# A change to a kernel

A Trainium2 kernel in raw Bass. Each change is traced through the code before it is run; then its result is given, and at the end why.

## The inputs

From the reference program:

~~~python
D_MODEL = 1024
BATCH = 1
SEQ = 512
DEPTH = 2
N_MIXERS = 2
MIX_WIDTH = D_MODEL
X_WIDTH = D_MODEL // 4
N_X_HEADS = 4
X_HEAD_DIM = X_WIDTH // N_X_HEADS
SEQ_MIX_WIDTH = MIX_WIDTH - X_WIDTH
LIN_HEAD_DIM = 128
N_LIN_HEADS = SEQ_MIX_WIDTH // LIN_HEAD_DIM
CONV_WIDTH = 4
CHUNK = 64
SB_HEAD_DIM = 64
N_SB_HEADS = SEQ_MIX_WIDTH // SB_HEAD_DIM
SB_BLOCK = 128
N_MEM = 256
D_FF = 4 * D_MODEL
EPS = 1e-6
N_A_LAYERS = (DEPTH + 1) // 2
N_B_LAYERS = DEPTH // 2
IN_A = 4 * SEQ_MIX_WIDTH + 2 * N_LIN_HEADS + X_WIDTH
IN_B = 3 * SEQ_MIX_WIDTH + X_WIDTH
DEPTH_2 = 1
HG_HEADS = 8
HG_DK = 128
HG_DV = D_MODEL // HG_HEADS
HG_KW = HG_HEADS * HG_DK
HG_VW = HG_HEADS * HG_DV
HG_CHUNK = 32
CONV_WIDTH_2 = D_MODEL
CONV_K = 31
IN_SIZES = (HG_KW, HG_KW, HG_VW, HG_VW, CONV_WIDTH_2, CONV_WIDTH_2, D_MODEL, D_MODEL)
IN_SPLITS = tuple(int(s) for s in np.cumsum(IN_SIZES)[:-1])
N_IN = sum(IN_SIZES)
PEER_HEADS = 8
PEER_NKEYS = 128
PEER_EXPERTS = PEER_NKEYS * PEER_NKEYS
def setup_inputs(seed=0):
    out = dict(first_inputs(seed))
    for name, value in second_inputs(seed + 1).items():
        if name != "x":
            out[name + "_2"] = value
    return out
def setup_inputs(seed=0):
    import zlib
    import numpy as np
    out = dict(_drawn_inputs(seed))
    spreads = {}
    factors = {'mem_norm': 3.521,
     'dt_bias_a': 8.0,
     'ada_b_2': 7.698,
     'norm1_g_2': 8.0,
     'lb_logits_2': 3.765,
     'hg_norm_g_2': 8.0,
     'conv_b_2': 64.0,
     'conv_ln_g_2': 64.0,
     'conv_ln_b_2': 64.0,
     'norm2_g_2': 40.023,
     'final_g_2': 7.812}
    for name, (base, spread) in spreads.items():
        noise = np.random.default_rng([zlib.crc32(name.encode()), seed]).standard_normal(out[name].shape)
        drawn = base * np.exp(spread * noise) if base else spread * noise
        out[name] = jnp.asarray(drawn.astype(out[name].dtype))
    for name, factor in factors.items():
        out[name] = (out[name] * factor).astype(out[name].dtype)
    return out
~~~

## The kernel

This version passes the check below. Parts that the changes do not touch are left out, as marked.

~~~python
from contextlib import ExitStack
import concourse.bass as bass
from concourse import mybir
F32 = mybir.dt.float32
F32R = mybir.dt.float32r
U32 = mybir.dt.uint32
ALU = mybir.AluOpType
ACT = mybir.ActivationFunctionType
AX_X = mybir.AxisListType.X
P = 128
SEQ = 512
D = 1024
DT = D // P
TT = SEQ // P
DEPTH = 2
XW = D // 4
XT = XW // P
XH = 4
XD = XW // XH
# ... lines 20 to 25 stand in the diff
NMEM = 256
FF = 4 * D
FT = FF // P
# ... lines 29 to 38 left out
UNIT_N = 256
# ... lines 40 to 63 left out
        self.sem, self.n, self.bank, self.use = sem, n, bank, use
# ... lines 65 to 67 left out
        self.slot, self.load, self.before = slot, load, before
        self.then, self.split, self.own, self.high, self.space = None, None, None, None, None
def build(nc, a, out):
    ctx = ExitStack()
    with ctx:
        def sb(name, shape, dt=F32):
            return ctx.enter_context(nc.sbuf_tensor(name, shape, dt))
        def sem(name):
            return ctx.enter_context(nc.semaphore(name))
# ... lines 77 to 80 left out
        H = sb("normed", [P, DT, SEQ])
        with nc.sbuf_tensor("split_branch", [P, DT, SEQ], F32R) as split_Y:
            pass
        Y = sb("branch", [P, DT, SEQ])
        ARENA = 24960
        with nc.sbuf_tensor("split_arena", [P, ARENA], F32R) as split_arena:
            pass
        arena = sb("arena", [P, ARENA])
        ident = sb("ident", [P, P])
        ones = sb("ones", [P, P])
        neg_ones = sb("neg_ones", [P, P])
        neg_tri = sb("neg_tri", [P, P])
        causal = sb("causal", [P, P])
# ... lines 94 to 100 left out
        c_col = sb("silu_c", [P, DT])
        lb = sb("lower_bound", [P, 2, DT])
        eps = sb("eps", [P, 1])
        tok = sb("token_scalars", [P, 6, TT * LH])
        memk = sb("mem_keys", [P, DEPTH, XT, NMEM])
# ... lines 106 to 112 stand in the diff
        at = 0
        for name, n in VROWS:
            voff[name] = at
# ... lines 116 to 119 left out
        def region(off, tiles, width=SEQ):
            return arena[:, off:off + tiles * width].rearrange("p (t n) -> p t n", n=width)
        landed = [sem(f"weights_landed{i}") for i in range(RING)]
        half_done = sem("half_unit_done")
        row_done = sem("row_summed")
        psum_full = sem("psum_full")
        bank_out = [sem(f"bank_read{i}") for i in range(8)]
# ... lines 127 to 130 left out
        act_chain = sem("act_step")
        dve_chain = sem("dve_step")
# ... lines 133 to 136 left out
        def aux(bank):
            count["aux"] += 1
            uses[bank] += 1
            return Tile(psum_full, count["aux"], bank, uses[bank])
        slot_units = [[] for _ in range(RING)]
        def unit(src, cols=UNIT_N, slot=None):
            slot = len(units) % RING if slot is None else slot
            held = slot_units[slot]
            u = Unit(len(units), src, cols, slot, len(held) + 1, held[-1] if held else None)
            held.append(u)
            units.append(u)
            return u
        def half_tile(u, half, bank):
            uses[bank] += 1
            return Tile(half_done, 2 * u.u + half + 1, bank, uses[bank])
# ... lines 152 to 155 left out
        ada_units, ada_tiles = [], []
# ... lines 157 to 176 left out
        def plan_memory(l, ada):
# ... lines 178 to 184 left out
            key_tiles.append([half_tile(uk, h, h) for h in range(2)])
            value_tiles.append([half_tile(uv, h, 2 + h) for h in range(2)])
# ... lines 187 to 198 stand in the diff
                u.split = split_halves[0]
                split_halves[0] += 2
# ... lines 201 to 239 left out
        for i in range(4 * LH):
            if i == 2 * LH:
                plan_memory(1, True)
            if i % 2 == 0:
# ... lines 244 to 253 stand in the diff
                elif what in ("turn0", "turn1"):
                    cross[0]["turn"][x].append(aux(7 if what == "turn0" else 4))
                elif what == "out":
# ... lines 257 to 476 left out
        gate_f = region(3 * LH * SEQ, LH)
        intra_f = region(4 * LH * SEQ, LH)
# ... lines 479 to 486 stand in the diff
        state = Y[:, 0:2, :].rearrange("p a (h e) -> p (a h) e", e=P)
        conv_pad = Y[:, :, :].rearrange("p a n -> p (a n)")[:, 0:4 * (SEQ + CONV_A - 1)].rearrange(
            "p (i n) -> p i n", i=4)
        prob_of = [x.rearrange("p a (b m) -> p (a b) m", m=NMEM) for x in (gate_f[:, 0:2, :], region(6 * LH * SEQ - 2 * SEQ, 2))]
        prob_t_of = [gate_f[:, 2:4, :], region(A_SMALL, 2)]
# ... lines 492 to 499 stand in the diff
        kdec_tok = tok[:, 3, :].rearrange("p (h n) -> p h n", n=TT)
        chunk_decay = tok[:, 4, :].rearrange("p (h n) -> p h n", n=TT)
        soft = sb("softmax_rows", [P, 4, TT])
        def split_region(off, tiles, width=SEQ):
            return split_arena[:, off:off + tiles * width].rearrange("p (t n) -> p t n", n=width)
# ... lines 505 to 539 left out
        mem_n = region(2 * LH * SEQ, DT, NMEM)
# ... lines 541 to 607 left out
        conv_ready = sem("conv_ready")
        silu_ready = sem("silu_ready")
        tap_copied = sem("conv_tile_copied")
# ... lines 611 to 617 stand in the diff
        hs_ready = sem("head_square_ready")
        hr_ready = sem("head_rstd_ready")
        hn_out = sem("head_norm_ready")
# ... lines 621 to 683 left out
        gates_act = sem("gate_logs_ready")
        tok_exp = sem("token_decay_ready")
        def full(eng, t):
            eng.wait_ge(t.sem, t.n)
        def have(eng, t):
            eng.wait_ge(bank_out[t.bank], t.use)
# ... lines 690 to 693 left out
        def free(pe, t):
            if t.use > 1:
                pe.wait_ge(bank_out[t.bank], t.use - 1)
        class Chain:
# ... lines 698 to 703 left out
            def link(self, ins):
                self.eng.wait_ge(self.s, self.mark(ins))
            def wait(self, n):
                self.eng.wait_ge(self.s, n)
        def bc_mid(ap, n):
            return ap.unsqueeze(1).to_broadcast([ap.shape[0], n, ap.shape[1]])
# ... lines 710 to 715 left out
        def blk(ap, n):
            return ap[:, n * P:(n + 1) * P]
# ... lines 718 to 794 left out
        def _(pool):
# ... lines 796 to 883 left out
            pool.wait_ge(half_done, 2 * (wide_units[-1].u + 1))
# ... lines 885 to 914 left out
            for r in range(NROW):
# ... lines 916 to 921 left out
                elif slot_of[r] >= 8:
                    pool.wait_ge(half_done, 2 * (rest_units[PH - 3].u + 1))
                elif slot_of[r] >= 6:
                    pool.wait_ge(half_done, 2 * (first_units[slot_of[r] - 4].u + 1))
# ... lines 926 to 929 left out
        def _(pe):
            nrm = [0]
            def norm_sum(t, width=SEQ, sq=None):
                i = nrm[0]
                nrm[0] += 1
                free(pe, t)
                for k in range(DT):
                    pe.wait_ge(sq_ready, DT * i + k + 1)
                    m = pe.matmul(psum[t.bank][:, 0:width], ones[:], sqb[:, k % 2, 0:width] if sq is None else sq[:, k, :],
                                  start=k == 0, stop=k == DT - 1)
                    if k == DT - 1:
                        m.then_inc(psum_full, 1)
# ... lines 942 to 957 stand in the diff
            def project(us, tiles, rhs, width=SEQ, ready=None):
                for j, u in enumerate(us):
                    pe.wait_ge(landed[u.slot], 16 * u.load)
                    for h in range(2):
                        product(u, h, tiles[2 * j + h], rhs, width, ready if j == 0 and h == 0 else None)
                    modulation(u.then)
            def product(u, h, t, rhs, width=SEQ, ready=None):
# ... lines 965 to 969 left out
                m.then_inc(half_done, 1)
            def modulation(u):
# ... lines 972 to 978 left out
                for h in range(2):
                    pe.matmul(psum[t.bank][:, c + h:c + h + 1], mod_part[u.layer][:, u.ada % 2, h * P:(h + 1) * P], ones[:, 0:1],
                              start=True, stop=True).then_inc(half_done, 1)
            pre = [0]
            def normed(k):
                pe.wait_ge(norm_out, DT * pre[0] + k + 1)
            def turn(t, parts):
                free(pe, t)
                at = 0
                for src in parts:
                    r, c = src.shape
                    m = pe.transpose(psum[t.bank][0:c, at:at + r], src, ident[0:r, 0:r])
                    at += r
                m.then_inc(psum_full, 1)
            def cross_scores(l, x):
                r = slice((x % 2) * XD, (x % 2) * XD + XD)
                for b in range(2):
# ... lines 996 to 1001 left out
                    m.then_inc(psum_full, 1)
# ... lines 1003 to 1005 left out
            def cross_value(l, x):
# ... lines 1007 to 1013 left out
                m.then_inc(psum_full, 1)
# ... lines 1015 to 1033 left out
            def split_product(u, h, w, t, a_hi, a_lo, ready=None, order=range(DT)):
# ... lines 1035 to 1038 left out
                m.then_inc(half_done, 1)
            def split_first(us, w, tiles, a_hi, a_lo, ready, order=range(DT), part=slice(0, DT)):
                for i, k in list(enumerate(order))[part]:
                    ready(i)
                    for j, t in enumerate(tiles):
# ... lines 1044 to 1049 left out
                        if i == DT - 1:
                            m.then_inc(half_done, 1)
# ... lines 1052 to 1061 left out
            def mlp(l):
# ... lines 1063 to 1066 left out
                def quarter(i, first):
# ... lines 1068 to 1075 left out
                    for k in range(DT):
                        pe.wait_ge(up_ready, i * QT + (FT * l + k + 1))
                        for h, t in enumerate(m["down_tiles"][0:2]):
# ... lines 1079 to 1081 left out
                            if k == DT - 1:
                                x.then_inc(half_done, 1)
# ... lines 1084 to 1089 left out
                    quarter(i, 0)
                total_sum(m["post"], H, 2)
            normed_x = [H[:, k, :] for k in range(DT)]
# ... lines 1093 to 1102 stand in the diff
                        m = pe.matmul(psum[t.bank][:, 0:XW], mem_n[:, k, n * P:(n + 1) * P], block_of(uv, k, 0, XW),
                                      start=k == 0, stop=k == DT - 1)
# ... lines 1105 to 1136 stand in the diff
                    free(pe, t)
                    pe.wait_ge(hs_ready, i + 1)
                    pe.matmul(psum[t.bank][:], ones[:], l2_sq[i % L2_GROUP], start=True, stop=True).then_inc(psum_full, 1)
            for t in memq_tiles[0]:
# ... lines 1141 to 1143 left out
            for i, t in enumerate(qkv_tiles):
                u = qkv_units[i // 2]
                if i == 2 * LH:
                    memory_keys(1)
                    memory_values(1)
                pe.wait_ge(split_ready, u.split + i % 2 + 1)
                free(pe, t)
                split_product(u, i % 2, column_w, t, high_in[0], each(split_H),
# ... lines 1152 to 1176 stand in the diff
                    for t, rhs in ((kk, k_f), (qk, q_f)):
                        free(pe, t)
                        for n in range(TT):
                            m = pe.matmul(blk(psum[t.bank], n), blk(k_f[:, h, :], n), blk(rhs[:, h, :], n), start=True,
# ... lines 1181 to 1187 stand in the diff
                        t = d["X"][lv][j]
                        free(pe, t)
                        pe.wait_ge(lvl_ready, (g * LEVELS + lv) * GH + j + 1)
                        for n in range(TT):
                            m = pe.matmul(blk(psum[t.bank], n), blk(B_t[j], n), blk(T_t[j], n) if lv else ident[:],
                                          start=True, stop=True)
                        m.then_inc(psum_full, 1)
                    if not lv:
                        continue
                    for j in range(GH):
# ... lines 1198 to 1202 left out
                        if lv < LEVELS - 1:
# ... lines 1204 to 1206 left out
                            m.then_inc(psum_full, 1)
                        for n in range(TT):
                            m = pe.matmul(blk(psum[t.bank], n), blk(X_t[j], n), blk(U_t[j], n), start=True, stop=True)
                        m.then_inc(psum_full, 1)
# ... lines 1211 to 1213 left out
                for j, h in enumerate(heads):
# ... lines 1215 to 1220 left out
                    m.then_inc(psum_full, 1)
# ... lines 1222 to 1226 left out
                    m.then_inc(psum_full, 1)
# ... lines 1228 to 1230 left out
            for n, st in enumerate(scan):
                for g in range(2):
                    if n:
# ... lines 1234 to 1239 left out
                        m.then_inc(psum_full, 1)
# ... lines 1241 to 1501 left out
            def first_half(j, h):
# ... lines 1503 to 1511 left out
                m.then_inc(half_done, 1)
            def first_head():
# ... lines 1514 to 1517 left out
                for k in range(DT):
                    normed(k)
                    for h, t in enumerate(first_tiles[0]):
                        m = pe.matmul(blk(psum[t.bank], 0), block_of(u, k, h * P), H[:, k, 0:P], start=k == 0, stop=k == DT - 1)
                        if k == DT - 1:
                            m.then_inc(half_done, 1)
# ... lines 1524 to 1537 left out
            for i in range(NGRP):
# ... lines 1539 to 1547 left out
                if i == gain_at:
                    for x, t in enumerate(gain_turns):
# ... lines 1550 to 1554 left out
                        m.then_inc(psum_full, 1)
                if i in x_turn_at:
                    n = x_turn_at[i]
                    for x, t in enumerate(x_turns[n]):
                        turn(t, [blk(X[:, 4 * x + j, :], n) for j in range(4)])
        @block.scalar
# ... lines 1561 to 1568 stand in the diff
            def norm_scale(t, src, ready, width=SEQ, sq=None):
                for k in range(DT):
                    ready(act, k)
                    if k >= 2 and sq is None:
# ... lines 1573 to 1578 left out
            def norm_factor(t, width=SEQ, scale=1.0 / D, i=0):
                full(act, t)
                act.activation(rstd[:, i, 0:width], psum[t.bank][:, 0:width], ACT.Ln, bias=eps[:, 0:1],
                               scale=scale).then_inc(bank_out[t.bank], 1)
                have(act, t)
                act.activation(rstd[:, i, 0:width], rstd[:, i, 0:width], ACT.Exp, scale=-0.5).then_inc(rstd_ready, 1)
            def head_scale(tiles, base, src, scale, ready=None, tail=None):
                def finish(i):
# ... lines 1587 to 1590 left out
                    act.activation(rstd[:, i % 2, :], psum[t.bank][:], ACT.Ln, bias=eps[:, 0:1],
                                   scale=scale).then_inc(bank_out[t.bank], 1)
                    have(act, t)
                    act.activation(rstd[:, i % 2, :], rstd[:, i % 2, :], ACT.Exp, scale=-0.5).then_inc(hr_ready, 1)
# ... lines 1595 to 1606 left out
            def take(t, dst, func=ACT.Copy, width=SEQ, rows=slice(0, P)):
                full(act, t)
                act.activation(dst, psum[t.bank][rows, 0:width], func).then_inc(bank_out[t.bank], 1)
            def cross_exp(l, x):
                for b in range(2):
                    t = cross[l]["sc"][x][b]
                    act.wait_ge(neg_max, 2 * (XH * l + x) + b + 1)
                    for n in range(2):
                        m = act.activation(prob_of[l][:, 2 * b + n, :], psum[t.bank][:, n * NMEM:(n + 1) * NMEM], ACT.Exp,
                                           bias=soft[:, 0, 2 * b + n:2 * b + n + 1], scale=XD ** -0.5,
                                           accum_out=soft[:, 1, 2 * b + n:2 * b + n + 1])
# ... lines 1618 to 1623 stand in the diff
            def high_half(u, h, w):
                hi, _ = [x.rearrange("p (k n) -> p k n", n=P) for x in w(u.split + h)]
                act.wait_ge(landed[u.slot], 16 * u.load)
                act.activation(hi, raw(u)[:, :, h * P:(h + 1) * P], ACT.Copy).then_inc(high_ready, 1)
# ... lines 1628 to 1637 left out
            def out_high(l, k):
                act.activation(high_in[l][k], mixed_in[k], ACT.Copy).then_inc(in_high, 1)
# ... lines 1640 to 1644 left out
            def mlp(l):
                m = mlps[l]
                for k in range(DT):
                    residual(act, k)
                    act.activation(in_hi[:, k, :], X[:, k, :], ACT.Identity, scale=vcol("norm_pre_mlp", DT * l + k)).then_inc(
                        in_high, 1)
                    act.activation(Y[:, k, :], X[:, k, :], ACT.Square).then_inc(sq_ready, 1)
                norm_factor(m["norm"])
                with act.Fori(0, QUARTERS) as i:
                    for j, t in enumerate(m["up_tiles"]):
# ... lines 1655 to 1657 left out
                        act.activation(hid_hi[:, j, :], sqb[:, j % 2, :], ACT.Copy).then_inc(hid_high, 1)
# ... lines 1659 to 1668 left out
            for k in range(DT):
                act.activation(mem_n[:, k, :], mem_f[:, k, :], ACT.Square).then_inc(sq_ready, 1)
            norm_factor(norms[1], NMEM, i=1)
            for k in range(DT):
                act.wait_ge(s_x[k // 4], 16)
                act.activation(H[:, k, :], X[:, k, :], ACT.Square).then_inc(sq_ready, 1)
# ... lines 1675 to 1687 left out
            for k in range(DT):
                act.wait_ge(norm_out, DT + k + 1)
                act.activation(high_in[0][k], H[:, k, :], ACT.Copy).then_inc(in_high, 1)
# ... lines 1691 to 1710 stand in the diff
                act.activation(qkv[i], psum[t.bank][:], ACT.Silu).then_inc(bank_out[t.bank], 1)
            def l2_squares(x):
# ... lines 1713 to 1717 left out
            def l2_factors(x):
                log_exp_table()
                for i in range(L2_GROUP * x, L2_GROUP * (x + 1)):
# ... lines 1721 to 1724 left out
                    act.activation(l2_rstd[i % L2_GROUP], psum[t.bank][:], ACT.Ln, bias=eps[:, 0:1]).then_inc(
                        bank_out[t.bank], 1)
                for i in range(L2_GROUP * x, L2_GROUP * (x + 1)):
                    have(act, l2_sums[i])
                    act.activation(l2_rstd[i % L2_GROUP], l2_rstd[i % L2_GROUP], ACT.Exp, scale=-0.5).then_inc(hr_ready, 1)
            for i, t in enumerate(qkv_tiles):
                if i == 2 * LH:
                    silu(i - 1)
                    take_keys(1)
                    column_high(i)
# ... lines 1735 to 1743 stand in the diff
                    if i >= 4:
                        act.wait_ge(conv_ready, i - 3)
                    act.activation(pad, psum[t.bank][:], ACT.Copy).then_inc(tap_copied, 1)
# ... lines 1747 to 1755 stand in the diff
                    silu(i - 1)
                if i + 3 < 4 * LH and not 2 * LH <= i + 3 < 2 * LH + 3:
# ... lines 1758 to 1766 left out
            for g, d in enumerate(delta):
                for j in range(GH):
                    gb = d["prep"][j][0]
                    full(act, gb)
                    act.activation(T_t[j], psum[gb.bank][:], ACT.Exp).then_inc(eg_ready, 1)
                    have(act, gb)
                    act.activation(kdec_tok[:, g * GH + j, :], kdec_tok[:, g * GH + j, :], ACT.Exp)
                    act.activation(U_t[j], U_t[j], ACT.Exp).then_inc(dexp_ready, 1)
# ... lines 1775 to 1782 left out
            for n, st in enumerate(scan):
                for g in range(2):
                    t = st["o"][g]
                    full(act, t)
                    act.activation(q_f[:, g * GH:(g + 1) * GH, n * P:(n + 1) * P], psum[t.bank][:, 0:GH * P].rearrange(
                        "p (h c) -> p h c", c=P), ACT.Copy).then_inc(bank_out[t.bank], 1)
# ... lines 1789 to 1802 left out
            for k in range(DT):
                residual(act, k)
                act.activation(split_Y[:, k, :], X[:, k, :], ACT.Identity, scale=vcol("norm_pre_mix", DT + k)).then_inc(
                    in_high, 1)
                act.activation(H[:, k, :], X[:, k, :], ACT.Square).then_inc(sq_ready, 1)
            norm_factor(norms[2])
            for k in range(DT):
                act.activation(H[:, k, :], X[:, k, :], ACT.Identity, scale=vcol("norm_pre_mix", DT + k)).then_inc(norm_out, 1)
            act.wait_ge(lb_exp, 1)
            act.activation(lb[:], lb[:], ACT.Exp).then_inc(lb_exp, 1)
            full(act, factor_turn)
            act.activation(rstd_tok[:], psum[factor_turn.bank][:, 0:TT], ACT.Copy).then_inc(bank_out[factor_turn.bank], 1)
# ... lines 1815 to 1818 left out
            for i, t in enumerate(sv_tiles):
                full(act, t)
                j, h = divmod(i, 2)
                for n in range(2):
                    m = act.activation(sv_tok[:, 2 * h + n, j * UNIT_N:(j + 1) * UNIT_N],
                                       psum[t.bank][:, n * UNIT_N:(n + 1) * UNIT_N], ACT.Identity,
                                       scale=rstd_tok[:, 2 * h + n:2 * h + n + 1])
# ... lines 1826 to 1895 left out
            for k, t in enumerate(zq_tiles):
                take(t, hq_f[:, k, :])
                if k == 2:
                    for x in range(DT):
                        act.wait_ge(scaled, x + 1)
                        act.activation(Y[:, x, :], Y[:, x, :], ACT.Silu, scale=vcol("conv_ln_g_2", x),
                                       bias=vcol("conv_ln_b_2", x)).then_inc(ln_out, 1)
# ... lines 1903 to 1910 left out
            def head_rms(h):
# ... lines 1912 to 1915 left out
                act.activation(head_rstd[h % 2], psum[t.bank][:], ACT.Ln, bias=eps[:, 0:1],
                               scale=1.0 / P).then_inc(bank_out[t.bank], 1)
# ... lines 1918 to 1967 left out
            def block_factor(t, cols):
                full(act, t)
                act.activation(last_rstd[:, cols], psum[t.bank][:, cols], ACT.Ln, bias=eps[:, 0:1],
                               scale=1.0 / D).then_inc(bank_out[t.bank], 1)
# ... lines 1972 to 2057 left out
        def _(dve):
# ... lines 2059 to 2061 left out
            def take(t, dst, width=SEQ, rows=slice(0, P)):
                full(dve, t)
                dve.tensor_copy(dst, psum[t.bank][rows, 0:width]).then_inc(bank_out[t.bank], 1)
# ... lines 2065 to 2071 left out
            def add_square(sq, k, last=DT - 2):
                if k == 0:
                    return
                dve.wait_ge(sq_ready, sq_seen[0] + k + 1)
                m = dve.tensor_tensor(sq[:, 0, :], sq[:, 0, :], sq[:, k, :], ALU.add)
                if k < last:
                    ch.link(m)
                else:
                    m.then_inc(sq_total, 1)
            def squares_done(n=1):
                sq_seen[0] += DT * n
# ... lines 2083 to 2097 left out
            def sum_modulation(u):
                if u.layer:
                    dve.wait_ge(landed[u.slot], 16 * u.load)
                    dve.tensor_tensor(raw(u), raw(u), bc_last(c_col[:], UNIT_N), ALU.mult).then_inc(mod_scaled, 1)
                dve.wait_ge(mod_scaled, u.ada + 1)
                if u.ada >= 2:
                    dve.wait_ge(half_done, 2 * (ada_units[u.ada - 2].u + 1))
                dve.tensor_reduce(mod_part[u.layer][:, u.ada % 2, :], raw(u).rearrange("p k n -> p n k"), AX_X,
                                  ALU.add).then_inc(mod_sum, 1)
# ... lines 2107 to 2112 left out
            def add_branch_split(post, pre, hi, lo, base, sq=Y):
# ... lines 2114 to 2116 left out
                for k in range(DT + 1):
# ... lines 2118 to 2124 left out
                    if k < DT:
                        ch.wait(marks[k])
                        dve.tensor_tensor(X[:, k, :], X[:, k, :], Y[:, k, :], ALU.add).then_inc(x_ready, 1)
# ... lines 2128 to 2130 left out
            def mlp(l):
# ... lines 2132 to 2134 left out
                def quarter(i, first, last):
# ... lines 2136 to 2147 left out
                    for k, t in enumerate(m["down_tiles"]):
                        dve.wait_ge(t.sem, i * 16 + t.n)
                        if first:
                            dve.tensor_copy(Y[:, k, :], psum[t.bank][:]).then_inc(bank_out[t.bank], 1)
                        else:
                            dve.tensor_tensor(Y[:, k, :], Y[:, k, :], psum[t.bank][:], ALU.add).then_inc(bank_out[t.bank], 1)
# ... lines 2154 to 2168 left out
            def cross_prob(l, x):
# ... lines 2170 to 2172 left out
                dve.tensor_tensor(prob_of[l], prob_of[l], bc_last(soft[:, 3, :], NMEM), ALU.mult).then_inc(prob_ready, 1)
# ... lines 2174 to 2176 left out
            def cross_step(l, what, x):
# ... lines 2178 to 2180 left out
                elif what == "turn1":
                    take(cross[l]["turn"][x][1], prob_t_of[l][:, 1, :])
                elif what == "out":
                    cross_take(l, x)
# ... lines 2185 to 2221 stand in the diff
                dve.wait_ge(tap_ready, i + 1)
                for j in range(CONV_A - 1):
                    m = dve.scalar_tensor_tensor(acc, conv_pad[:, i % 4, j:j + SEQ], vcol("conv_w_a", j * 3 * LH + i), acc,
                                                 ALU.mult, ALU.add)
                    if j < CONV_A - 2:
                        ch.link(m)
                    else:
                        m.then_inc(conv_ready, 1)
            def l2_scale(x):
                for i in range(L2_GROUP * x, L2_GROUP * (x + 1)):
# ... lines 2232 to 2246 stand in the diff
                    cross_step(0, what, x)
                    if what == "l2":
                        l2_scale(x)
            keep_modulation(0)
            for g, d in enumerate(delta):
                heads = range(g * GH, (g + 1) * GH)
                for j, h in enumerate(heads):
                    gb, kk, qk, bb = d["prep"][j]
# ... lines 2255 to 2261 left out
                    dve.tensor_tensor(kdec_tok[:, h, :], psum[gb.bank][:, P - 1::P], gc_tok[:, :, h],
                                      ALU.subtract).then_inc(bank_out[gb.bank], 1)
# ... lines 2264 to 2273 left out
                    dve.tensor_tensor(L_t[j], L_t[j], psum[bb.bank][:], ALU.mult).then_inc(bank_out[bb.bank], 1)
# ... lines 2275 to 2345 left out
            layer_ada = [u for u in ada_units if u.layer == 1]
            done_ada = 0
# ... lines 2348 to 2725 left out
def kernel(**inputs):
# ... lines 2727 to 2729 left out
    def partitions(w):
        return w.reshape(-1, P, w.shape[1]).transpose(1, 0, 2)
    def units_of(w):
        return np.concatenate([x.reshape(-1, UNIT_K, P, x.shape[1] // UNIT_N, UNIT_N).transpose(0, 3, 2, 1, 4).reshape(
            -1, P, UNIT_K * UNIT_N) for x in w])
    wa = inputs["w_in_a"][0]
    tables = {"peer_uv": np.concatenate([inputs["peer_u_2"][0], inputs["peer_v_2"][0]], axis=1),
# ... lines 2737 to 2743 stand in the diff
        tables[name] = units_of(inputs[name])
    nc = bacc.Bacc("TRN2", target_bir_lowering=False, num_devices=1)
# ... lines 2746 to 2753 left out
~~~

## The check

Each version is built for the chip and then run in the instruction-level simulator with its race detector on. The run must end, and the outputs must be finite and agree with the reference within bounds. A version can fail by a data race, a semaphore race, a deadlock, NaN or inf, wrong values, a read of memory that it has not written, or a refusal by the build. The simulator fills memory that was never written with NaN and refuses most reads of bytes that still belong to an earlier tile.

## Change 1, to the kernel above

~~~diff
--- before.py
+++ after.py
@@ -20,6 +20,7 @@
 MW = D - XW
 MT = MW // P
 LH = MW // P
+HC = 32 + LH
 SH = MW // 64
 SD = 64
 CONV_A = 4
@@ -106,7 +107,7 @@
         memv = sb("mem_values", [P, DEPTH, 2, XW])
         sqb = sb("squares", [P, 2, SEQ])
         rstd = sb("rstd", [P, 2, SEQ])
-        small6 = sb("head_scalars", [LH, 2])
+        small6 = sb("head_scalars", [P, 2])
         rstd_tok = sb("rstd_tokens", [P, TT])
         psum = [ctx.enter_context(nc.psum_tensor(f"bank{i}", [P, 512], F32)) for i in range(8)]
         voff = {}
@@ -187,12 +188,11 @@
         mem_sum = aux(4)
         plan_memory(0, False)
         norms = [aux(5), mem_sum]
+        head_unit = unit(a["w_head_a"], HC)
+        head_tile = half_tile(head_unit, 1, 6)
         uses_q = unit(a["w_mem_q_a"])
         memq_units = [[uses_q]]
         memq_tiles = [[half_tile(uses_q, h, h) for h in range(2)]]
-        head_unit = unit(a["w_head_a"], 2 * LH)
-        head_tile = half_tile(head_unit, 1, 6)
-        head_turn = aux(7)
         split_halves, own_halves, high_halves = [0], [0], [0]
         def split_units(us, high=False):
             for u in us:
@@ -244,10 +244,8 @@
                 qkv_units.append(unit(a["w_in_a"][i // 2]))
                 follow(qkv_units[-1])
             qkv_tiles.append(half_tile(qkv_units[-1], i % 2, i % 4))
-            if i == 0:
-                decay_sum, beta_turn = aux(7), aux(6)
-            elif i == 1:
-                decay_turn = aux(7)
+            if i == 1:
+                head_turn = aux(7)
             for what, x in beside(i):
                 if what == "scores":
                     cross[0]["sc"][x] += [aux(4), aux(6)]
@@ -479,8 +477,10 @@
         kdec_f = region(5 * LH * SEQ, LH)
         memq_f = region(6 * LH * SEQ, XT)
         A_SMALL = (6 * LH + XT) * SEQ
-        beta6 = arena[0:LH, A_SMALL:A_SMALL + SEQ]
-        gc6 = arena[0:LH, A_SMALL + SEQ:A_SMALL + 2 * SEQ]
+        head_rows = arena[:, A_SMALL:A_SMALL + SEQ]
+        beta6, gc6 = head_rows[0:LH], head_rows[HC - LH:HC]
+        soft6, decay6 = arena[HC - LH:HC, A_SMALL + SEQ:A_SMALL + 2 * SEQ], Y[HC - LH:HC, 6, :]
+        dt6, rate6 = [small6[HC - LH:HC, i:i + 1] for i in range(2)]
         spare = region(A_SMALL + 2 * SEQ, 8)
         pool512 = [Y[:, i, :] for i in range(8)] + [spare[:, i, :] for i in range(8)]
         L_t, B_t, T_t, U_t, X_t = [[pool512[5 * j + i] for j in range(GH)] for i in range(5)]
@@ -492,8 +492,6 @@
         l2_sq = [sqb[:, 0, :], sqb[:, 1, :], Y[:, 6, :]]
         l2_rstd = [rstd[:, 0, :], rstd[:, 1, :], Y[:, 7, :]]
         qkv = [region(0, 3 * LH)[:, i, :] for i in range(3 * LH)]
-        decay_in, decay_abs = tok[:, 5, :], tok[:, 3, :]
-        dt_row, decay_row = tok[:, 4, 0:LH], tok[:, 4, LH:2 * LH]
         beta_tok = tok[:, 0, :].rearrange("p (n h) -> p n h", h=LH)
         gc_tok = tok[:, 1, :].rearrange("p (n h) -> p n h", h=LH)
         bg_tok = tok[:, 2, :].rearrange("p (n h) -> p n h", h=LH)
@@ -611,7 +609,6 @@
         tap_ready = sem("conv_first_tap_ready")
         beta_ready = sem("beta_ready")
         rows_ready = sem("head_rows_ready")
-        head_in = sem("decay_input_ready")
         factors_ready = sem("l2_factor_ready")
         s_small = sem("head_scalars_landed")
         gates_ready = sem("gates_ready")
@@ -942,16 +939,16 @@
                     elif sq is None:
                         m.then_inc(sq_used, 1)
             sums = [0]
-            def total_sum(t, sq, alone=1):
+            def total_sum(t, sq, alone=1, width=SEQ):
                 i = nrm[0]
                 nrm[0] += 1
                 sums[0] += 1
                 free(pe, t)
                 pe.wait_ge(sq_total, sums[0])
-                pe.matmul(psum[t.bank][:], ones[:], sq[:, 0, :], start=True, stop=False)
+                pe.matmul(psum[t.bank][:, 0:width], ones[:], sq[:, 0, :], start=True, stop=False)
                 for k in range(DT - alone, DT):
                     pe.wait_ge(sq_ready, DT * i + k + 1)
-                    m = pe.matmul(psum[t.bank][:], ones[:], sq[:, k, :], start=False, stop=k == DT - 1)
+                    m = pe.matmul(psum[t.bank][:, 0:width], ones[:], sq[:, k, :], start=False, stop=k == DT - 1)
                 m.then_inc(psum_full, 1)
             def block_of(u, k, c, n=P):
                 return (ring[:, u.slot, :] if u.space is None else u.space)[:, k * u.cols + c:k * u.cols + c + n]
@@ -1093,10 +1090,12 @@
             normed_mem = [mem_n[:, k, :] for k in range(DT)]
             def memory_keys(l, ready=None):
                 project([kv_units[l][0]], key_tiles[l], normed_mem, NMEM, ready)
-            def memory_values(l):
+            def memory_values(l, between=None):
                 uv = kv_units[l][1]
                 pe.wait_ge(landed[uv.slot], 16 * uv.load)
                 for n in range(2):
+                    if n and between:
+                        between()
                     t = value_tiles[l][n]
                     free(pe, t)
                     for k in range(DT):
@@ -1105,32 +1104,18 @@
                     m.then_inc(half_done, 1)
                 modulation(uv.then)
             pe.wait_ge(s_const, 1)
-            norm_sum(norms[1], NMEM, mem_n)
+            total_sum(norms[1], mem_n, width=NMEM)
             memory_keys(0, normed)
             pre[0] += 1
-            memory_values(0)
-            total_sum(norms[0], H)
-            project(memq_units[0], memq_tiles[0], normed_x, ready=normed)
-            pre[0] += 1
+            memory_values(0, lambda: total_sum(norms[0], H))
             pe.wait_ge(landed[head_unit.slot], 16 * head_unit.load)
             free(pe, head_tile)
-            for n in range(TT):
-                for k in range(DT):
-                    m = pe.matmul(psum[head_tile.bank][:, n * 2 * LH:(n + 1) * 2 * LH], blk(H[:, k, :], n),
-                                  block_of(head_unit, k, 0, 2 * LH), start=k == 0, stop=k == DT - 1)
-                if n % 2:
-                    m.then_inc(half_done, 1)
-            free(pe, head_turn)
-            pe.wait_ge(s_small, 32)
-            for i in range(2):
-                m = pe.matmul(psum[head_turn.bank][:, i * LH:(i + 1) * LH], small6[:, i:i + 1].to_broadcast([LH, P]),
-                              ident[0:LH, 0:LH], start=True, stop=True)
-            m.then_inc(psum_full, 1)
-            def decay_rows():
-                pe.wait_ge(gates_ready, 1)
-                free(pe, decay_sum)
-                pe.matmul(psum[decay_sum.bank][:, 0:TT * LH], causal[:], decay_in, start=True, stop=True).then_inc(psum_full, 1)
-                turn(beta_turn, [beta_tok[:, n, :] for n in range(TT)])
+            for k in range(DT):
+                normed(k)
+                m = pe.matmul(psum[head_tile.bank][0:HC, :], block_of(head_unit, k, 0, HC), H[:, k, :], start=k == 0, stop=k == DT - 1)
+            m.then_inc(half_done, 2)
+            pre[0] += 1
+            project(memq_units[0], memq_tiles[0], normed_x)
             def l2_group(x):
                 for i in range(L2_GROUP * x, L2_GROUP * (x + 1)):
                     t = l2_sums[i]
@@ -1152,25 +1137,23 @@
                               (lambda k: pe.wait_ge(in_split, k + 1)) if i == 0 else None)
                 if i % 2:
                     modulation(u.then)
-                if i == 0:
-                    decay_rows()
-                elif i == 1:
-                    have(pe, decay_sum)
-                    turn(decay_turn, [gc_tok[:, n, :] for n in range(TT)])
+                if i == 1:
+                    pe.wait_ge(beta_ready, 1)
+                    pe.wait_ge(gates_ready, 1)
+                    turn(head_turn, [blk(head_rows[0:HC], n) for n in range(TT)])
                 for what, x in beside(i):
                     cross_step(0, what, x)
                     if what == "l2":
                         l2_group(x)
             for t in qkv_tiles:
                 have(pe, t)
-            have(pe, beta_turn)
-            have(pe, decay_turn)
+            have(pe, head_turn)
             for g, d in enumerate(delta):
                 heads = range(g * GH, (g + 1) * GH)
                 for j, h in enumerate(heads):
                     gb, kk, qk, bb = d["prep"][j]
                     free(pe, gb)
-                    pe.matmul(psum[gb.bank][:], ident[0:LH, h:h + 1].to_broadcast([LH, P]), gc6, start=True,
+                    pe.matmul(psum[gb.bank][:], ident[:, HC - LH + h:HC - LH + h + 1].to_broadcast([P, P]), head_rows, start=True,
                               stop=True).then_inc(psum_full, 1)
                     if j == 0 and g == 0:
                         pe.wait_ge(hn_out, 2 * LH)
@@ -1181,7 +1164,7 @@
                                           stop=True)
                         m.then_inc(psum_full, 1)
                     free(pe, bb)
-                    pe.matmul(psum[bb.bank][:], ident[0:LH, h:h + 1].to_broadcast([LH, P]), beta6, start=True,
+                    pe.matmul(psum[bb.bank][:], ident[:, h:h + 1].to_broadcast([P, P]), head_rows, start=True,
                               stop=True).then_inc(psum_full, 1)
                 for lv in range(LEVELS):
                     for j in range(GH):
@@ -1561,8 +1544,8 @@
         def _(act):
             ch = Chain(act, act_chain)
             act.dma_start(vec[:, 0:VN], a["vectors"]).then_inc(s_vec, 16)
-            act.dma_start(small6[:, 0:1], a["dt_bias_a"].rearrange("o h -> h o")).then_inc(s_small, 16)
-            act.dma_start(small6[:, 1:2], a["a_log_a"].rearrange("o h -> h o")).then_inc(s_small, 16)
+            act.dma_start(dt6, a["dt_bias_a"].rearrange("o h -> h o")).then_inc(s_small, 16)
+            act.dma_start(rate6, a["a_log_a"].rearrange("o h -> h o")).then_inc(s_small, 16)
             nrm = [0]
             def log_exp_table():
                 act.preload_act_table_set("natural_log_exp_and_others")
@@ -1618,6 +1601,9 @@
                     m.then_inc(bank_out[t.bank], 1)
             def cross_step(l, what, x):
                 if what == "scores":
+                    if l == 0 and x == 1:
+                        have(act, head_turn)
+                        act.activation(tok[:, 2, :], tok[:, 1, :], ACT.Exp).then_inc(tok_exp, 1)
                     cross_exp(l, x)
                 elif what == "turn0":
                     take(cross[l]["turn"][x][0], prob_t_of[l][:, 0, :])
@@ -1691,20 +1677,19 @@
             take_values(0)
             column_high(0)
             column_high(1)
+            full(act, head_tile)
+            raw6 = psum[head_tile.bank]
+            act.wait_ge(rows_ready, 1)
+            act.activation(beta6, raw6[0:LH, :], ACT.Sigmoid).then_inc(beta_ready, 1)
+            act.wait_ge(s_small, 32)
+            log_exp_table()
+            ch.link(act.activation(soft6, raw6[HC - LH:HC, :], ACT.Abs, bias=dt6))
+            ch.link(act.activation(soft6, soft6, ACT.Exp, scale=-1.0))
+            act.activation(soft6, soft6, ACT.Ln, bias=1.0).then_inc(gates_act, 1)
+            act.activation(rate6, rate6, ACT.Exp).then_inc(gates_act, 1)
             for t, dst in zip(memq_tiles[0], (memq_f[:, 0, :], memq_f[:, 1, :])):
                 take(t, dst)
             column_high(2)
-            full(act, head_tile)
-            head_out = psum[head_tile.bank][:, 0:TT * 2 * LH].rearrange("p (n h) -> p n h", h=2 * LH)
-            act.activation(beta_tok, head_out[:, :, 0:LH], ACT.Sigmoid).then_inc(beta_ready, 1)
-            full(act, head_turn)
-            log_exp_table()
-            act.activation(dt_row, psum[head_turn.bank][:, 0:LH], ACT.Copy).then_inc(rows_ready, 1)
-            act.activation(decay_row, psum[head_turn.bank][:, LH:2 * LH], ACT.Exp).then_inc(bank_out[head_turn.bank], 1)
-            act.wait_ge(head_in, 1)
-            ch.link(act.activation(decay_abs, decay_in, ACT.Abs))
-            ch.link(act.activation(decay_abs, decay_abs, ACT.Exp, scale=-1.0))
-            act.activation(decay_abs, decay_abs, ACT.Ln, bias=1.0).then_inc(gates_act, 1)
             def silu(i):
                 t = qkv_tiles[i]
                 act.wait_ge(conv_ready, i + 1)
@@ -1735,9 +1720,6 @@
                     column_high(i + 1)
                     take_values(1)
                     column_high(i + 2)
-                if i == 1:
-                    have(act, decay_sum)
-                    act.activation(tok[:, 2, :], tok[:, 1, :], ACT.Exp).then_inc(tok_exp, 1)
                 if i < 3 * LH:
                     pad = conv_pad[:, i % 4, CONV_A - 1:]
                     full(act, t)
@@ -1747,9 +1729,6 @@
                     act.wait_ge(tap_copied, i + 1)
                     act.activation(psum[t.bank][:], psum[t.bank][:], ACT.Copy,
                                    scale=vcol("conv_w_a", (CONV_A - 1) * 3 * LH + i)).then_inc(tap_ready, 1)
-                    if i == 0:
-                        full(act, beta_turn)
-                        act.activation(beta6, psum[beta_turn.bank][0:LH, :], ACT.Copy).then_inc(bank_out[beta_turn.bank], 1)
                 else:
                     take(t, gate_f[:, i - 3 * LH, :], ACT.Silu)
                 if 1 <= i <= 3 * LH and i != 2 * LH:
@@ -2185,37 +2164,43 @@
             dve.wait_ge(s_const, 1)
             dve.wait_ge(s_vec, 16)
             dve.memset(conv_pad[:, :, 0:CONV_A - 1], 0.0)
+            dve.memset(head_rows, 0.0).then_inc(rows_ready, 1)
+            for k in range(1, DT - 1):
+                add_square(mem_n, k)
+            squares_done()
             normalize(mem_f, mem_n, lambda k: vcol("mem_norm", k), NMEM, 1)
-            squares_done()
             for k in range(1, DT - 1):
                 add_square(H, k)
             squares_done()
             normalize(X, H, lambda k: vcol("norm_pre_mix", k))
-            head_out = psum[head_tile.bank][:, 0:TT * 2 * LH].rearrange("p (n h) -> p n h", h=2 * LH)
-            by_head = decay_in.rearrange("p (n h) -> p n h", h=LH)
+            full(dve, head_tile)
+            dve.wait_ge(s_small, 32)
+            ch.link(dve.tensor_scalar(decay6, psum[head_tile.bank][HC - LH:HC, :], dt6, 0.0, ALU.add, ALU.max))
+            dve.wait_ge(beta_ready, 1)
+            dve.wait_ge(gates_act, 1)
+            dve.sem_inc(bank_out[head_tile.bank], 1)
+            ch.link(dve.tensor_tensor(decay6, decay6, soft6, ALU.add))
+            dve.wait_ge(gates_act, 2)
+            ch.link(dve.tensor_scalar(decay6, decay6, rate6, -1.0, ALU.mult, ALU.mult))
             dve.wait_ge(rows_ready, 1)
-            dve.wait_ge(beta_ready, 1)
-            m = dve.tensor_tensor(by_head, head_out[:, :, LH:], bc_mid(dt_row, TT), ALU.add)
-            m.then_inc(head_in, 1)
-            dve.wait_ge(head_in, 1)
-            dve.sem_inc(bank_out[head_tile.bank], 1)
-            have(dve, head_turn)
-            dve.wait_ge(gates_act, 1)
-            ch.link(dve.scalar_tensor_tensor(decay_in, decay_in, 0.0, decay_abs, ALU.max, ALU.add))
-            dve.scalar_tensor_tensor(by_head, by_head, -1.0, bc_mid(decay_row, TT), ALU.mult, ALU.mult).then_inc(gates_ready, 1)
-            full(dve, head_tile)
+            for n in range(TT):
+                m = dve.tensor_tensor_scan(blk(gc6, n), ones[HC - LH:HC, :], blk(decay6, n), 0.0, ALU.mult, ALU.add)
+            m.then_inc(gates_ready, 1)
+            layer_ada = [u for u in ada_units if u.layer == 0]
+            sum_modulation(layer_ada[0])
+            full(dve, memq_tiles[0][1])
             for k in range(DT):
                 dve.wait_ge(in_high, k + 1)
                 dve.tensor_tensor(split_H[:, k, :], H[:, k, :], f32(high_in[0][k]), ALU.subtract).then_inc(in_split, 1)
-            def decay_sums():
-                take(decay_sum, tok[:, 1, :], width=TT * LH)
-            def decay_factors():
-                full(dve, decay_turn)
-                dve.tensor_copy(gc6, psum[decay_turn.bank][0:LH, :]).then_inc(bank_out[decay_turn.bank], 1)
+            def token_heads():
+                full(dve, head_turn)
+                turned = psum[head_turn.bank][:, 0:TT * HC].rearrange("p (n c) -> p n c", c=HC)
+                dve.tensor_copy(beta_tok, turned[:, :, 0:LH])
+                dve.tensor_copy(gc_tok, turned[:, :, HC - LH:HC]).then_inc(bank_out[head_turn.bank], 1)
+            def token_decay():
                 dve.wait_ge(tok_exp, 1)
                 dve.tensor_tensor(tok[:, 2, :], tok[:, 2, :], tok[:, 0, :], ALU.mult)
             dve.wait_ge(s_const, 2)
-            layer_ada = [u for u in ada_units if u.layer == 0]
             def convolve_in(i):
                 t = qkv_tiles[i]
                 acc = psum[t.bank][:]
@@ -2232,15 +2217,15 @@
                     dve.wait_ge(hr_ready, i + 1)
                     dve.scalar_tensor_tensor(qkv[i], qkv[i], P ** -0.5 if i < LH else 1.0, l2_rstd[i % L2_GROUP], ALU.mult,
                                              ALU.mult).then_inc(hn_out, 1)
-            done_ada = 0
+            done_ada = 1
             for i in range(4 * LH):
                 while done_ada < len(layer_ada) and layer_ada[done_ada].u < qkv_units[i // 2].u + 2:
                     sum_modulation(layer_ada[done_ada])
                     done_ada += 1
-                if i == 1:
-                    decay_sums()
-                elif i == 2:
-                    decay_factors()
+                if i == 2:
+                    token_heads()
+                elif i == 5:
+                    token_decay()
                 if i < 3 * LH:
                     convolve_in(i)
                 for what, x in beside(i):
@@ -2737,7 +2722,7 @@
               "x": partitions(inputs["x"][0].T), "mem": partitions(inputs["mem"][0].T),
               "vectors": np.concatenate([inputs[n].reshape(-1, P) for n, _ in VROWS]).T,
               "w_in_a": units_of(wa[None, :, 0:4 * MW]),
-              "w_head_a": partitions(wa[:, 4 * MW:4 * MW + 2 * LH]).reshape(P, -1),
+              "w_head_a": partitions(np.insert(wa[:, 4 * MW:4 * MW + 2 * LH], [LH] * (HC - 2 * LH), 0.0, axis=1)).reshape(P, -1),
               "w_mem_q_a": units_of(wa[None, :, 4 * MW + 2 * LH:])[0],
               "peer_keys_2": inputs["peer_keys_2"].reshape(HP * NKEY, P).T}
     for name in ("w_in_b", "w_mem_kv", "w_out", "w_up", "w_down", "ada_w_2", "w_in_2", "w_a_2", "w_b_2", "w_out_2", "peer_wq_2"):
~~~

### Trace

1. Hunks in order.
 - `HC = 32 + LH` = 38, and `small6` becomes [P, 2].
 - The head unit is planned before `uses_q`; `head_turn` moves to i == 1 on bank 7; `decay_sum`, `beta_turn` and `decay_turn` go.
 - `head_rows` is a 128-partition row block, with `beta6` on partitions 0..5 and `gc6` on 32..37; `soft6`, `decay6`, `dt6` and `rate6` are new.
 - `decay_in` and its companions in `tok`, and `head_in`, go.
 - `total_sum` gains a width, and `memory_values` gains `between`.
 - PE: the head product is transposed into bank 6, and one turn replaces three.
 - PE: the gate and beta broadcasts contract over 128 rows.
 - ACT: the head chain moves before the memq takes, and the token exp moves to scores x == 1.
 - DVE: memset, memory square sums, scan, early `sum_modulation`, `token_heads`, `token_decay`.
 - Host: zero columns are inserted in the head weights.

2. Host layout. `np.insert` at index 6, 26 times, gives columns 0..5 beta, 6..31 zero, 32..37 decay: 38 columns. `block_of(head_unit, k, 0, HC)` steps by `u.cols` = 38, so the last block ends at 304, inside a unit. The output is `[0:HC, :]`, 38 × 512 fp32, exactly one bank. Layouts agree.

3. Memory norm. DVE adds k = 1..6 of `mem_n`, and k = 6 raises `sq_total` to 1. PE waits `sq_total` 1, multiplies tile 0 (256 wide, equal to width), then waits `sq_ready` 8 and adds tile 7. The H sum takes `sq_total` 2 and `sq_ready` 16. Is DVE stuck before it can feed the H sum? `normalize(mem_f, ...)` needs the ACT factor, which needs only the first sum. ACT squares X after `norm_factor(norms[1], ...)`. PE reaches the H sum between value halves, whose banks 2 and 3 are at first use. No cycle.

4. Counts of `psum_full`. `mem_sum` is planned first and `norms[0]` second; PE issues them in that order. At i == 1 the plan takes `head_turn` before `beside(1)`, and PE turns before its cross steps. The order matches.

5. Counts of `half_done`. Plan order is keys 0, values 0, head, memq, and PE runs the same order. The head unit now gives `m.then_inc(half_done, 2)` at once, and `head_tile` was planned with half 1, so its target is 2u + 2. Nobody printed waits for 2u + 1 of it. The Trainium skill's overview of key constraints speaks of compute increments of 1; no printed line shows a refusal of 2, so this stays a small build risk.

6. H reads. `pre[0]` is 1 at the head product, so `normed(k)` waits 9..16. memq follows on the same queue. DVE later overwrites H through `split_H`. Which is the last PE reader? Now memq, and `full(dve, memq_tiles[0][1])` covers it; `in_high` covers the ACT reader.

7. Head rows. `dve.memset(head_rows, 0.0).then_inc(rows_ready, 1)` fills all 128 partitions. ACT waits `rows_ready` before writing `beta6`, and DVE waits it before the scans. Rows 6..31 and 38..127 stay 0, so the 128-row contraction with `ident[:, HC - LH + h ...]` picks row 32 + h, and `ident[:, h:h + 1]` picks beta. No NaN times zero arises. Could the early memset hit another tenant? The placement of `mem_f` is left out; the printed neighbours are `memq_f` below 19456, `soft6` from 19968 and `spare` from 20480, and `prob_t_of[1]`, used only in layer 1, lies on the same bytes.

8. Decay arithmetic. DVE forms max(x + dt, 0) in `decay6`; ACT forms |x + dt|, exp(-·), ln(1 + ·) in `soft6`, linked each time. DVE waits `gates_act` 1 for the add and 2 for `rate6`. The product is -exp(a_log)·softplus. The scan with ones restarts at 0.0 for each 128-column block, as the causal matmul did. Both SBUF inputs start at partition 32, one quadrant, as are `gc6` and the pointer scalars. `ones` is covered by `s_const`. `decay6` lies in Y tile 6, beyond `conv_pad`, which ends at 2060; `l2_sq[2]` reuses it only after convolutions that DVE issues later.

9. Bank 6 readers. ACT reads rows 0..5 and then 32..37; DVE reads rows 32..37. Is anything ordering the two reads of quadrant 1? DVE's `wait_ge(beta_ready, 1)` and `wait_ge(gates_act, 1)` now come after its read, where the old code waited `beta_ready` first. Nothing orders them. The Trainium skill's PSUM page says read against read on one bank and quadrant collides when simultaneous. In time, ACT first does a 512-column Sigmoid and then `log_exp_table()`, about 1.3 µs by the ScalarE page, before Abs; DVE is idle when `full` fires and needs about 0.65 µs. Overlap in quadrant 1 is unlikely, and both accesses only read, so no data depends on the order. The release is sound: `sem_inc(bank_out[...])` follows the linked DVE read, `beta_ready` and `gates_act` 1. An exposure, not a certain fault.

10. Turn. PE at i == 1 waits `beta_ready` and `gates_ready`. The four transposes of [38, 128] land at columns 0, 38, 76, 114, and DVE views 152 columns as (n c). `gc_tok` takes columns 32..37 and `beta_tok` 0..5. The bank is released on the second copy, which finishes after the first on a FIFO engine.

11. Token decay. ACT waits `have(act, head_turn)`, satisfied at DVE i == 2, before its exp. DVE waits `tok_exp` at i == 5 before `convolve_in(5)`. Could that lock? ACT at i ≤ 5 needs `conv_ready` at most 5, given by `convolve_in(4)`. So scores x == 1 at i ≤ 5 is safe; at i = 6 `silu(5)` would block. The body of `beside` is left out, so this remains unresolved.

12. Early `sum_modulation(layer_ada[0])`. It waits `mod_scaled` 1; the layer-0 scaling lines are left out. The first ada unit follows the first qkv unit, and in the old order DVE waited for it before the first convolution. `done_ada = 1` prevents a second sum. ACT needs nothing from DVE's split before `column_high(2)`: the old code issued that call ahead of the wait on `head_in`.

13. Weighing. Everything visible agrees in value, count and order. The riskiest new access is DVE's unordered read of `psum[head_tile.bank][HC - LH:HC, :]` beside ACT's; both are reads, and the later waits close the release. Next come the hidden position of scores x == 1 and the increment of 2. The forecast is that the version passes, with a bank conflict the leading alternative.

Verdict before the run: it passes the check (chance of passing: 66 in 100).

### Result

The version failed with a data race.

~~~text
PsumBankConflict: PSUM bank conflict (core 0): Activation READ(bank6) and the earlier DVE READ(bank6) both use PSUM bank 6, partitions 32-63, and nothing orders them: the earlier instruction is DVE instruction #31 and engine Activation is only synchronized with DVE instructions through #30.
Prior Instruction I-16747 : DVE TensorScalarPtr wait:S[head_scalars_landed]>=32 out=[dt.float32@branch_set+134144:[[4096, 6], [1, 512]]] in=[dt.float32@bank6_set+16384:[[512, 6], [1, 512]], dt.float32@head_scalars_set+64:[[2, 6], [1, 1]], 0] op0=AluOpType.add reverse0=False op1=AluOpType.max reverse1=False apply_transpose=False is_tensor_scalar_addr=False is_scalar_tensor_tensor=False is_tensor_tensor_scan=False negate_second_output=False  update:S[dve_step]++1
Current Instruction I-13886 : ACT Activation out=[dt.float32@arena_set+818688:[[24960, 6], [1, 512]]] in=[dt.float32@bank6_set+16384:[[512, 6], [1, 512]], dt.float32@head_scalars_set+64:[[2, 6], [1, 1]], 1, 0] func=ActivationFunctionType.Abs  update:S[act_step]++1
~~~

## Trying a fix

Step 9 found this: the prior instruction is DVE's `decay6` read of bank6, the current one ACT's Abs; both name 6 partitions in 32-63. ACT is synchronized only through DVE #30, before #31. The repair must order the pair; `gates_act` 1, raised after Abs, already can.

~~~diff
--- before.py
+++ after.py
@@ -2176,7 +2176,7 @@
             full(dve, head_tile)
             dve.wait_ge(s_small, 32)
-            ch.link(dve.tensor_scalar(decay6, psum[head_tile.bank][HC - LH:HC, :], dt6, 0.0, ALU.add, ALU.max))
             dve.wait_ge(beta_ready, 1)
             dve.wait_ge(gates_act, 1)
+            ch.link(dve.tensor_scalar(decay6, psum[head_tile.bank][HC - LH:HC, :], dt6, 0.0, ALU.add, ALU.max))
             dve.sem_inc(bank_out[head_tile.bank], 1)
             ch.link(dve.tensor_tensor(decay6, decay6, soft6, ALU.add))
~~~

Abs is linked before the Exp and Ln that lead to `gates_act` 1, so DVE's read of bank 6 now follows ACT's last read there. The same waits stood directly after the linked read, and ACT does not need that read to reach them, so no cycle is added. No count or space changes. What remains is a fault hidden behind this one, chiefly the left-out position of scores x == 1 against `token_decay`. Chance of passing: 77 in 100.

The patched version passed the check.

The run confirms that the pair is ordered once DVE's read stands behind both waits; the patched version was not run on a chip. The patch cures the fault. DVE's add and max now also wait for ACT's Exp and Ln, which do not read bank 6. Neither wait was tried alone; by the code `beta_ready` covers only the Sigmoid, so `gates_act` 1 is the wait that orders Abs before the read. Another place, not tried, is ACT: a wait before Abs for DVE's linked read.

## Why change 1 failed

The rule, from the message and the Trainium skill's PSUM page alike: two engines on one bank and 32-partition quadrant need an order, reads included. Before the change ACT read the head tile once, in the Sigmoid, and `dve.wait_ge(beta_ready, 1)` stood before DVE's read. The change added ACT's Abs on partitions 32 to 37 and put DVE's read ahead of its waits on `beta_ready` and `gates_act`.

On a chip, the PSUM page measures that overlapping reads raise `PSUM_COLLISION` and mostly return wrong data. Whether these two overlap in time was not run.

The trace in hindsight. The forecast was wrong at step 9. That step found the exact pair, wrote "Nothing orders them" and cited the page, then set it aside because overlap was "unlikely" and "both accesses only read, so no data depends on the order". The second reason is false: the page says colliding readers mostly get wrong data. The first is a time estimate, and no semaphore enforces it. The check includes a race detector, so a missing order sufficed. Step 13 did name this read the riskiest access and a bank conflict the leading alternative, but repeated "both are reads" and still forecast a pass.

For the table switch the estimate took only the load of about 1.3 µs; the ScalarE page gives about 2.66 µs with its drain. A longer gap is still no order.

Steps 5 and 11 left the `half_done` increment of 2 and a possible lock open; the patched version keeps both places, was built and ended.

To carry over. When a change adds an access to a PSUM bank or moves a wait past one, list every pair of accesses by different engines in each bank and 32-partition quadrant, reads included, and require that semaphores order each pair, directly or through other waits; an estimated time gap or "only reads" does not close it.
